# Two transformer layers with latent attention, two-map attention and feed-forward blocks

A Trainium2 kernel in Tile, and a series of changes to it. Each change is traced through the code, then its result is given.

The kernel runs 1024 tokens of width 1024 through two layers, each an attention of eight heads followed by a feed-forward block. Most operands are kept as a rounded high part and the low remainder, and products such as `mm3` sum three tensor-engine matmuls per operand pair into a one-bank PSUM tile. `attention` walks 64 pairs of head and query block: it scores blocks ahead of use, transposes finished probabilities on the tensor engine, mixes them with the values per group of two blocks, and runs the projections listed in `fill` after each block. The vector engine drains scores with bias and row extremum, the scalar engine takes the exponential, and DRAM tiles carry attention outputs between phases. Tile derives the semaphores from the program order of reads and writes and hands out slots per tag; `behind` adds a few ordering edges.

## The inputs

The reference program's inputs, by name, type and shape:

~~~text
x: float32 [1, 1024, 1024]
mla_w_in: float32 [1, 1024, 704]
mla_g_q: float32 [1, 384]
mla_g_kv: float32 [1, 256]
mla_w_uq: float32 [1, 384, 1536]
mla_w_ukv: float32 [1, 256, 2048]
mla_w_o: float32 [1, 1024, 1024]
diff_w_in: float32 [1, 1024, 3072]
diff_lam_q1: float32 [1, 64]
diff_lam_k1: float32 [1, 64]
diff_lam_q2: float32 [1, 64]
diff_lam_k2: float32 [1, 64]
diff_g_sub: float32 [1, 128]
diff_w_o: float32 [1, 1024, 1024]
ln_mix_g: float32 [2, 1024]
ln_mix_b: float32 [2, 1024]
ffn_w_gu: float32 [2, 1024, 5632]
ffn_w_down: float32 [2, 2816, 1024]
ln_ffn_g: float32 [2, 1024]
ln_ffn_b: float32 [2, 1024]
~~~

## The kernel

This version passes the check below. Parts that the changes do not touch are left out, as marked.

~~~python
import itertools
import math
from contextlib import ExitStack
import concourse.bass as bass
import concourse.tile as tile
from concourse import mybir
from concourse._compat import with_exitstack
F32 = mybir.dt.float32
F32R = mybir.dt.float32r
AF = mybir.ActivationFunctionType
ALU = mybir.AluOpType
PSUM = bass.MemoryType.PSUM
DRAM = bass.MemoryType.DRAM
P = 128
S = 1024
D = 1024
NTB = S // P
KD = D // P
H = 8
RQ = 384
RKV = 256
NQ = RQ // P
NKV = RKV // P
ROPE = 64
DFF = 2816
NFF = DFF // P
ALPHA = 4.0 ** 0.25
LN_EPS = 1e-5
RMS_EPS = 1e-6
MLA_SCALE = float(192.0 ** -0.5)
LAMBDA_INIT = 0.8 - 0.6 * math.exp(-0.3)
BIGF = 3.0e38
PS_BUFS = (4, 2, 2)
PS_BUFS_A = (2, 3, 3)
PS_BUFS_B = (3, 2, 2, 1)
LAG = 5
LINE = (
# ... lines 38 to 40 left out
LAST_ORDER = (6, 7, 4, 5, 2, 3, 0, 1)
# ... lines 42 to 74 left out
):
    nc = tc.nc
    V, A, G, T = nc.vector, nc.scalar, nc.gpsimd, nc.tensor
    cp = ctx.enter_context(tc.tile_pool(name="cp", bufs=1, side="right"))
    cst = cp.tile([P, 48], F32, tag="cst", name="cst")
    ones = cp.tile([P, P], F32R, tag="ones", name="ones")
    ident = cp.tile([P, P], F32, tag="ident", name="ident")
    cp.tile([P, 200], F32, tag="edge", name="edge")
    sp = ctx.enter_context(tc.tile_pool(name="sp", bufs=8))
    base = ctx.enter_context(tc.tile_pool(name="base", bufs=1))
    base.tile([P, 48], F32, tag="pad", name="pad")
    wp = ctx.enter_context(tc.tile_pool(name="wp", bufs=3))
    big = ctx.enter_context(tc.tile_pool(name="big", bufs=6))
    ps, ps_bufs, ps_stack = None, None, None
    def banks(name, bufs):
        nonlocal ps, ps_bufs, ps_stack
        if ps_stack is not None:
            ps_stack.close()
        ps_stack, ps_bufs = ExitStack(), bufs
        ps = ps_stack.enter_context(tc.tile_pool(name=name, bufs=1, space=PSUM, reuse_waits="tile"))
    banks("ps0", PS_BUFS_A)
    dr = ctx.enter_context(tc.tile_pool(name="dr", bufs=1, space=DRAM))
    mhalf = cst[:, 0:2]
    V.memset(mhalf, -0.5)
    mean = wp.tile([P, P], F32, tag="wr", name="mean", bufs=2)
    V.memset(mean, 1.0 / P)
    idle = ps.tile([P, 512], F32, tag="s", bufs=PS_BUFS_A[0], name="idle")
# ... lines 102 to 105 left out
    def f32(t):
        return t.bitcast(F32)
    def big_tile(name, dt=F32R):
        return big.tile([P, 2, 1024], dt, tag="big", name=name)
    def ps_s(name):
        return ps.tile([P, 512], F32, tag="s", bufs=ps_bufs[0], name=name)
    def ps_m(name):
        return ps.tile([P, 512], F32, tag="m", bufs=ps_bufs[1], name=name)
    def ps_t(name):
        return ps.tile([P, 512], F32, tag="t", bufs=ps_bufs[2], name=name)
    def ps_o(name):
        return ps.tile([P, 512], F32, tag="o", bufs=ps_bufs[3], name=name) if len(ps_bufs) > 3 else ps_m(name)
    def small(name, n=1, tag="small", bufs=22):
        return sp.tile([P, 2], F32, tag=tag, name=name, bufs=bufs)[:, :n]
    def load_w(src, cols, name, hi=None, lo=None, eng=None, raw=None, ins=False):
        if raw is None:
            raw = wp.tile([P, 1024], F32, tag="wr", bufs=2, name=f"r_{name}")
        ends["load"] = nc.sync.dma_start(raw[:, :cols], src).ins
        if hi is None:
            hi = wp.tile([P, 1024], F32R, tag="wh", name=f"h_{name}")
            lo = wp.tile([P, 1024], F32R, tag="wl", name=f"l_{name}")
        ends["hi"] = A.copy(hi[:, :cols], raw[:, :cols]).ins
        j = (eng or G).tensor_tensor(lo[:, :cols], raw[:, :cols], f32(hi[:, :cols]), ALU.subtract)
        ends["low"] = j.ins
        return (hi, j.ins) if ins else (hi, lo)
    def mm3(ps_out, pairs):
        n = len(pairs)
        for i, (lh, ll, rh, rl) in enumerate(pairs):
            T.matmul(ps_out, lh, rh, start=(i == 0), stop=False)
            T.matmul(ps_out, lh, rl, start=False, stop=False)
            T.matmul(ps_out, ll, rh, start=False, stop=(i == n - 1))
    def tr(ps_out, in_):
        return T.transpose(ps_out, in_, ident).ins
    def bcast_row(pool, src, n, name, tag, queue=None):
        t = pool.tile([P, n], F32, tag=tag, name=name, bufs=1)
        ends.setdefault("rows", []).append((queue or nc.gpsimd).dma_start(t, src.partition_broadcast(P)).ins)
        return t
    def behind(i, j):
        tc.add_manual_dep(
            i, j.name,
            mybir.DependencyInfo(mybir.DependencyClass.NoSync, mybir.DependencyReason.DATA),
            reason="kept in program order",
        )
    def layer_norm(z, sums, junk, y, g, b, name, dst, n=1):
        nmu, ssq, ve, rs = (
            small(f"{t}_{name}", 2, t if n > 1 else "small", 4 if n > 1 else 22) for t in ("nmu", "ssq", "ve", "rs")
# ... lines 152 to 182 left out
    def new_xT(pool, name):
        t = {
            (p, hf): pool.tile([P, KD, 512], F32R, tag=f"xT{p}{hf}", name=f"xT{p}{hf}_{name}")
            for hf in range(2) for p in range(2)
        }
        return [[t[p, hf] for hf in range(2)] for p in range(2)]
    ends = {}
    def softmax_block(lp, q_pass, s_bias, i, scale, name, sm=None):
        n = (i + 1) * P
        nb = 1 if n <= 512 else 2
        w = n // nb
        l = lp.tile([P, 1024], F32, tag="l", name=f"l_{name}")
        mx = BIGF
        for b in range(nb):
            s = ps_s(f"s_{name}_{b}")
            ks = slice(b * w, (b + 1) * w)
            for j, (lh, rh) in enumerate(q_pass):
                T.matmul(s[:, :w], lh, rh[:, ks], start=(j == 0), stop=(j == len(q_pass) - 1))
            bv = s_bias[:, 896 - P * i + b * w:896 - P * i + (b + 1) * w]
            m = small(f"mx_{name}_{b}")
            V.tensor_tensor_reduce(l[:, ks], s[:, :w], bv, -scale, mx, ALU.add, ALU.min, m)
            mx = m
        whole = sm is None
        if whole:
            sm = small(f"sm_{name}")
        ends["exp"] = A.activation(l[:, :n], l[:, :n], AF.Exp, bias=mx, scale=-1.0, accum_out=sm).ins
        if not whole:
            return l
        r = small(f"r_{name}")
        V.reciprocal(r, sm)
        return l, r
    def transpose_block(ptp, pts, l, i, name):
        qc = (i % 2) * P
        for jq in range(i // 4 + 1):
            nj = min(4, i + 1 - 4 * jq)
            pt = ps_t(f"pt_{name}_{jq}")
            for jj in range(nj):
                j = 4 * jq + jj
                tr(pt[:, jj * P:(jj + 1) * P], l[:, j * P:(j + 1) * P])
            for jp in range(2 * jq, 2 * jq + (nj + 1) // 2):
                n = min(2, i + 1 - 2 * jp)
                if i % 2 == 0:
                    pts[jp] = tuple(
                        ptp.tile([P, 2, 256], F32R, tag=f"pt{c}", name=f"pt{c}_{name}_{jp}") for c in "hl"
                    )
                src = pt[:, (jp % 2) * 256:(jp % 2) * 256 + n * P].rearrange("p (j q) -> p j q", j=n)
                hv, lv = (t[:, :n, qc:qc + P] for t in pts[jp])
                ends["pth"] = A.copy(hv, src).ins
                ends["ptl"] = V.tensor_tensor(lv, src, f32(hv), ALU.subtract).ins
    def pv_group(pts, g, v_of, name):
        po = ps_o(f"o_{name}")
        nj = 2 * g + 2
        for j in range(nj):
            hi, lo = pts[j // 2]
            vh, vl = v_of(j)
            c = slice(P, 256) if j == nj - 1 else slice(0, 256)
            first, last = j == 0, j == nj - 1
            for a, b, st, sp_ in ((vh, hi, first, False), (vh, lo, False, False), (vl, hi, False, last)):
                T.matmul(po[:, c], a, b[:, j % 2, c], start=st, stop=sp_, skip_group_check=True)
        return po
    def attention(score, turn, mix, fill, la, hp):
        blocks = [(h, i) for h in range(H - 1) for i in range(NTB)] + [(H - 1, i) for i in LAST_ORDER]
        for fn in fill.get(-1, ()):
            fn()
        for b in range(la):
            score(*blocks[b])
        for b, (h, i) in enumerate(blocks):
            if b and i % 2 == 0:
                mix(blocks[b - 1][0], blocks[b - 1][1] // 2)
            if b + la < len(blocks):
                with tc.high_priority(hp[0]):
                    score(*blocks[b + la])
            with tc.high_priority(hp[1]):
                turn(h, i)
            for fn in fill.get(b, ()):
                fn()
        mix(blocks[-1][0], blocks[-1][1] // 2)
    def out_proj(side, w_o, o_dram, x_src, x_dst, lng, lnb, xo):
        with tc.tile_pool(name="op0", bufs=2, side=side, reuse_waits="tile") as pool:
# ... lines 262 to 264 left out
            for h in range(H):
                dst = ()
                if h in (0, 1, 2, 3, 7):
                    t = big_tile(f"wo0_{h}")
                    dst = (t[:, 0], t[:, 1])
                elif h == 6:
                    t = pool.tile([P, 2, D], F32R, tag=f"wo{h}", name=f"wo0_{h}", bufs=1)
# ... lines 272 to 275 left out
                raw = wp.tile([P, 1024], F32, tag="wr", bufs=2, name=f"r_wo0_{h}")
# ... lines 277 to 282 left out
            for tb in LAST_ORDER:
                nm = f"a0_{tb}"
                of = pool.tile([P, H, P], F32, tag="of", name=f"of_{nm}", bufs=2)
                src = o_dram[tb // 2][:, :, (tb % 2) * P:(tb % 2) * P + P]
                nc.sync.dma_start(of, src.rearrange("h p q -> p h q"))
                ot = pool.tile([P, 2, D], F32R, tag="oh", name=f"oh_{nm}").rearrange("p a (h q) -> p a h q", h=H)
# ... lines 289 to 299 left out
                zy = pool.tile([P, 2, D], F32, tag="zy", name=f"zy_{nm}")
# ... lines 301 to 319 left out
    class OutProj:
        HEADS = H - 2
        def __init__(self, side, w_dr, o_dram, o_here, x_src, x_dst, scale):
            self.st = ExitStack()
            self.pool = self.st.enter_context(tc.tile_pool(name="op1", bufs=2, side=side, reuse_waits="tile"))
# ... lines 325 to 329 left out
            for h in range(H):
                if h < self.HEADS:
                    t = self.pool.tile([P, 2, D], F32, tag=f"wo{h}", name=f"wo1_{h}", bufs=1)
# ... lines 333 to 335 left out
                else:
                    t = [wp.tile([P, D], F32, tag=f"w{p}", name=f"w{p}o1_{h}") for p in "hl"]
# ... lines 338 to 340 left out
        def turned(self, tb, after=None):
# ... lines 342 to 344 left out
            of = (wp if k < 4 else self.pool).tile(
# ... lines 346 to 349 left out
            if tb == LAST_ORDER[0]:
                hl = [wp.tile([P, D], F32R, tag=f"w{p}", name=f"o{p}_{nm}") for p in "hl"]
            else:
                if first:
                    t = self.pool.tile([P, 2, D], F32R, tag="oh", name=f"oh_{nm}", bufs=1)
# ... lines 355 to 359 left out
        def of(self, tb):
            nm = f"a1_{tb}"
            k = LAST_ORDER.index(tb)
            first = k < 2
            if tb not in self.oh:
                self.turned(tb)
            if first:
                self.z[tb] = self.pool.tile([P, D], F32, tag=f"z{tb}", name=f"z_{nm}", bufs=1)
            elif k % 2 == 0:
                self.pair = big_tile(f"z_{nm}", F32)
            if not first:
                self.z[tb] = self.pair[:, k % 2]
            nc.sync.dma_start(self.z[tb], self.x_src[tb * P:(tb + 1) * P, :])
            self.sums[tb] = small(f"sum_{nm}", 2)
        def split(self, tb, hs, o, after=None):
            oh, ol = (t[:, hs] for t in self.oh[tb])
            i = A.activation(oh, o, AF.Copy, scale=self.scale).ins
            if after is not None:
                behind(i, after)
            V.scalar_tensor_tensor(ol, o, self.scale, f32(oh), ALU.mult, ALU.subtract)
        def product(self, tb, nh, heads, stop):
            if (tb, nh) not in self.m:
                where = ps_t if (nh and tb not in LAST_ORDER[:2]) or (tb, heads[0]) == (LAST_ORDER[1], self.HEADS) else ps_m
                self.m[tb, nh] = where(f"zp_a1_{tb}_{nh}_{heads[0]}")
            m, c = self.m[tb, nh], slice(nh * 512, nh * 512 + 512)
            oh, ol = self.oh[tb]
            start = heads[0] in (0, self.HEADS) and not (heads[0] and tb not in LAST_ORDER[:2])
            for h in heads:
                for a, w in ((oh, 0), (oh, 1), (ol, 0)):
                    T.matmul(
                        m, a[:, h, :], self.wo[h][w][:, c], start=(start and h == heads[0] and a is oh and w == 0),
                        stop=(stop and h == heads[-1] and a is ol), skip_group_check=True,
                    )
        def added(self, tb, nh, scale, last):
            z, c = self.z[tb], slice(nh * 512, nh * 512 + 512)
            kw = {"accum_out": self.sums[tb][:, nh:nh + 1]} if last else {}
            V.scalar_tensor_tensor(z[:, c], z[:, c], scale, self.m[tb, nh], ALU.mult, ALU.add, **kw)
        def early(self, tb, heads):
            for nh in range(2):
                self.product(tb, nh, heads, heads[-1] == self.HEADS - 1)
            if heads[-1] == self.HEADS - 1:
                for nh in range(2):
                    self.added(tb, nh, ALPHA, False)
                    del self.m[tb, nh]
        def late(self, tb):
            self.split(tb, slice(self.HEADS, H), self.o_here(tb))
            first = tb in LAST_ORDER[:2]
            for nh in range(2):
                self.product(tb, nh, range(self.HEADS if first else 0, H), True)
                self.added(tb, nh, 1.0 if first else ALPHA, True)
# ... lines 410 to 450 left out
    def new_x(pools, name):
        xo = {}
        for kh in range(2):
            xo[kh, 0] = [
                pools[0].tile([P, 4, 512], F32R, tag=f"x{p}{kh}", name=f"x{p}{kh}_{name}", bufs=1) for p in "hl"
            ]
        for tag, pool, keys in (("ra", pools[1], ((1, 0), (1, 1))), ("rb", pools[2], ((0, 0), (0, 1)))):
            for kh, th in keys:
                xo["r", kh, th] = pool.tile([P, 4, 512], F32, tag=tag, name=f"xr{kh}{th}_{name}", bufs=2)
        return xo
    def split(dst, src, eng):
        hi, lo = dst
        A.copy(hi, src)
        return eng.tensor_tensor(lo, src, f32(hi), ALU.subtract).ins
    turns = {"op": 0}
    def op_unit(src, eng, name, tags=("wh", "wl"), pool=None):
        tag = tags[turns["op"] % len(tags)]
        turns["op"] += 1
        where = wp if tag in ("wh", "wl") else pool
        t = where.tile([P, 2, 512], F32R, tag=tag, name=f"op_{name}", bufs=6 if pool is where else 3)
        turns["hi"] = A.copy(t[:, 0], src).ins
        turns["last"] = eng.tensor_tensor(t[:, 1], src, f32(t[:, 0]), ALU.subtract).ins
        return t
    def swap(side):
        return "left" if side == "right" else "right"
    def ffn(side, xo, xst, pending, layer, x_src, x_dst, lng, lnb, next_x, spare=()):
        nm = f"f{layer}"
        groups = ((0, 4), (4, 8), (8, 10), (10, 11))
        h_dr = [dr.tile([7, P, b - a, 512], F32, name=f"h_dr{layer}_{a}") for a, b in groups]
        xst[2].close()
        st = ExitStack()
        pool = st.enter_context(tc.tile_pool(name=f"ff{layer}", bufs=1, side=side, reuse_waits="tile"))
        pool4 = st.enter_context(tc.tile_pool(name=f"ft{layer}", bufs=1, side=swap(side), reuse_waits="tile"))
# ... lines 484 to 487 left out
        pg_dr = dr.tile([npre // 2, P, 4, 512], F32, name=f"pg_dr{layer}")
        def p1g0(n):
            t, i = (tmp[n], 2) if n in tmp and n > 1 else (pg[n // 2], 2 * (n % 2))
            return t[:, i], t[:, i + 1]
        def product(n, o, w, x, first, pr="9"):
            for k in range(4):
                kc = slice(k * P, (k + 1) * P)
                for a, b in ((0, 0), (0, 1), (1, 0)):
                    i = T.matmul(
                        o, w[:, a, kc], x[b][:, k, :], start=(first and k == 0 and (a, b) == (0, 0)),
                        stop=(k == 3 and a == 1), skip_group_check=True,
                    ).ins
                    if (n >= 20 or (n, pr) in ((19, "5"), (19, "4"))) and k == 0 and (a, b) == (0, 0) and "product" in ends:
                        behind(i, ends["product"])
            ends["product"] = i
        def load(n):
            if n in r or n >= NFF:
                return
            r[n] = big_tile(f"gr{layer}_{n}", F32).rearrange("p a (b c) -> p (a b) c", b=2)
            nc.sync.dma_start(r[n], w_gu[layer, order[n]])
        def load_pre(n, eng):
            if n % 2 == 0:
                pg[n // 2] = big_tile(f"pg{layer}_{n}", F32).rearrange("p a (b c) -> p (a b) c", b=2)
            t = wp.tile([P, 2, 512], F32, tag="wr", name=f"gp{layer}_{n}", bufs=2)
            nc.sync.dma_start(t, w_gu[layer, order[n], :, :2])
            for i, pr in enumerate("12"):
                ops[n, pr] = op_unit(t[:, i], eng, f"gp{layer}_{n}_{pr}")
                if layer and n == 3:
                    behind(turns["hi"], ends["p1"])
        begun, summed, allowed = set(), [], []
        def formed(*args):
            i = V.tensor_tensor(*args).ins
            if allowed:
                behind(i, allowed[-1])
        def prepare(n, pr):
# ... lines 523 to 536 left out
            if pr == "7":
                s3 = wp.tile([P, 2, 512], F32, tag="wr", name=f"s3_{layer}_{n}", bufs=2)[:, 0]
# ... lines 539 to 545 left out
        def added_up(*args):
            summed.append(V.tensor_tensor(*args).ins)
# ... lines 548 to 592 left out
        def new_tmp(n):
            if n == NFF - 1:
                tmp[n] = big_tile(f"tmp{layer}_{n}", F32).rearrange("p a (b c) -> p (a b) c", b=2)
                return
            tmp[n] = pool_a.tile([P, 4, 512], F32, tag="ra", name=f"tmp{layer}_{n}", bufs=2)
            if 1 < n < npre:
                nc.sync.dma_start(tmp[n][:, 2:4], pg_dr[n // 2][:, 2 * (n % 2):2 * (n % 2) + 2])
# ... lines 600 to 617 left out
        def gates(n):
            for pr in "12":
                for i in (n, n + 1):
                    consume(i, pr)
            if n:
                nc.sync.dma_start(pg_dr[n // 2], pg[n // 2])
# ... lines 624 to 635 left out
        for key, where in (("t2", pool), ("t1", pool), ("b22", pool), ("t3", pool), ("t4", pool4)):
            xs[key] = [
                where.tile([P, 4, 512], F32R, tag=f"{key}{p}", name=f"{key}{p}_{nm}") for p in "hl"
            ]
        def part(key, k, src, eng):
            split([t[:, k] for t in xs[key]], src[:, k], eng)
        stream = [(n, pr) for n in range(2) for pr in "53"]
# ... lines 643 to 679 left out
        pool = st.enter_context(tc.tile_pool(name=f"fd{layer}", bufs=1, side=side, reuse_waits="tile"))
        stx = ExitStack()
        poolh = stx.enter_context(tc.tile_pool(name=f"fh{layer}", bufs=2, side=swap(side), reuse_waits="tile"))
        poolx = stx.enter_context(tc.tile_pool(name=f"fx{layer}", bufs=1, side=swap(side), reuse_waits="tile"))
# ... lines 684 to 687 left out
        tt = {
            j: poolx.tile([P, 2, 512], F32, tag=f"tt{j}", name=f"tt{layer}_{j}")
            for j in (range(11) if swap(side) == "left" else reversed(range(11)))
        }
        chain, in_order, banks_read, w_low = [], [], [], []
        def load_down(dst, src):
            i = nc.sync.dma_start(dst, src).ins
            if in_order or len(chain) == 5:
                behind(i, chain[-1])
            chain.append(i)
        def from_h(s, name, tags=tags, late=False):
            for gi, (j0, j1) in enumerate(thirds):
                r = poolh.tile([P, 4, 512], F32, tag="rawh", name=f"rh{layer}_{name}_{gi}")
# ... lines 701 to 703 left out
                for j in range(j0, j1):
# ... lines 705 to 709 left out
                    yield t
        def w_block(kh, cs, name):
            for gi, (j0, j1) in enumerate(thirds):
                r = big_tile(f"rw{layer}_{name}_{gi}", F32).rearrange("p a (b c) -> p (a b) c", b=2)
                src = w_dn[layer, 11 * kh + j0:11 * kh + j1, :, cs].rearrange("f p c -> p f c")
                load_down(r[:, :j1 - j0], src)
                for j in range(j0, j1):
                    yield r[:, j - j0]
        def unit(src, name, eng=G, tags=tags):
            return op_unit(src, eng, f"w{layer}_{name}", tags, pool)
        def b11():
            for j in range(11):
                load_down(tt[j][:, 0], w_dn[layer, j, :, 0:512])
                yield unit(tt[j][:, 0], f"b11_{j}", V if j < early else G)
        def t1():
            for j in range(11):
                load_down(tt[j][:, 1], w_dn[layer, j, :, 512:1024])
                V.tensor_tensor(tt[j][:, 0], tt[j][:, 1], tt[j][:, 0], ALU.subtract)
                yield unit(tt[j][:, 0], f"t1_{j}")
        def t2():
            for j, r in enumerate(w_block(1, hi_half, "t2")):
                for i in range(2):
                    behind(V.tensor_tensor(tt[j][:, i], r, tt[j][:, i], ALU.subtract).ins, turns["h"])
                yield unit(tt[j][:, 0], f"t2_{j}")
        def t3():
            for j in range(11):
                yield unit(tt[j][:, 1], f"t3_{j}")
        def block(kh, cs, name):
            for j, r in enumerate(w_block(kh, cs, name)):
                yield unit(r, f"{name}_{j}")
        def t4():
            def subtracted():
                for j, r in enumerate(w_block(1, lo_half, "t4")):
                    i = V.tensor_tensor(r, r, tt[j][:, 0], ALU.subtract).ins
                    if j > 1:
                        behind(i, banks_read[-1] if j == 2 or next_x is not None else turns["last"])
                    yield r, i
# ... lines 747 to 751 left out
            for j in range(11):
                r = ready[j][0]
                t = poolx.tile([P, 2, 512], F32R, tag=f"tt{j}", name=f"wt4{layer}_{j}")
# ... lines 755 to 761 left out
        def step(o, h, w, tb, first, last):
            c = slice(tb * P, (tb + 1) * P)
            return [
                T.matmul(
                    o, h[:, a, c], w[:, b_], start=(first and (a, b_) == (0, 0)), stop=(last and a == 1),
                    skip_group_check=True,
                ).ins for a, b_ in ((0, 0), (0, 1), (1, 0))
            ]
        def whole(o, hs, ws, first):
            for j, (h, w) in enumerate(zip(hs, ws)):
                for tb in range(4):
                    step(o[tb], h, w, tb, first and j == 0, j == 10)
        def rows(half, tb):
            return tb + 4 - 4 * half
        def added(half, cs, o, tb, acc=None, scale=1.0):
            n = rows(half, tb)
            banks_read.append(V.scalar_tensor_tensor(
                z[n][:, cs], z[n][:, cs], scale, o, ALU.mult, ALU.add,
                **({} if acc is None else {"accum_out": sums[n][:, acc:acc + 1]}),
            ).ins)
        def finish(tb, junk, y=None):
            y = z[tb] if y is None else y
            return layer_norm(z[tb], sums[tb], junk, y, g, b, f"{nm}_{tb}", x_dst[tb * P:(tb + 1) * P, :],
                              2 if next_x is None and tb < 4 else 1)
        def accumulators(name, tag):
            if tag == "x":
                return [ps_s(f"d{name}{layer}_{t}") for t in range(4)]
            return [(ps_m if t < 2 else ps_t)(f"d{name}{layer}_{t}") for t in range(4)]
# ... lines 790 to 806 left out
        for tb in range(4):
            z[tb] = pool.tile([P, D], F32, tag="zd", name=f"z{layer}_{tb}", bufs=4)
        for tb in range(4, 8):
            z[tb] = pool.tile([P, D], F32, tag="zu", name=f"z{layer}_{tb}", bufs=4)
# ... lines 811 to 842 left out
        def last(t, y):
            added(1, lo_half, y4[t], t, 0)
            finish(t, [y4[t], y4[t]], y)
            ended[t] = [banks_read[-1]] + ends["ln"]
# ... lines 847 to 866 left out
        else:
# ... lines 868 to 877 left out
            junk = wp.tile([P, 2, 512], F32, tag="wr", name=f"junk_{nm}", bufs=2)
# ... lines 879 to 893 left out
    o_dr = [[dr.tile([H, P, 256], F32, name=f"o_dr{l}_{g}") for g in range(4)] for l in range(2)]
    wo_dr = [dr.tile([P, 2, D], F32, name=f"wo_dr{h}") for h in range(H)]
    xs_dr = [dr.tile([S, D], F32, name=f"xs_dr{l}") for l in range(3)]
    lat4 = [[big_tile(f"c{p}{hf}").rearrange("p a (b t) -> p (a b) t", b=2) for hf in range(2)] for p in range(2)]
    ast = ExitStack()
    krp = ast.enter_context(tc.tile_pool(name="krp", bufs=1))
    lat2 = [big_tile("ck_hi"), krp.tile([P, 2, S], F32R, tag="cklo", name="ck_lo")]
    kr1, kr2 = lat2[0][:, 1], lat2[1][:, 1]
    def lat(p, k, t0, n):
        if k < 4:
            return lat4[p][t0 // 512][:, k, t0 % 512:t0 % 512 + n]
        return lat2[p][:, 0, t0:t0 + n]
    early = ast.enter_context(tc.tile_pool(name="a1e", bufs=1))
    ba, cos, sin = (early.tile([P, S], F32, tag=n, name=n) for n in ("ba", "cos", "sin"))
    with tc.tile_pool(name="a0", bufs=2, side="right") as pool:
        xs, win = {}, []
        def load_x(tb, k0=0, k1=KD, queue=None):
            if tb not in xs:
                xs[tb] = [
                    pool.tile([P, D], dt, tag=tag, name=f"{tag}_{tb}", bufs=2 if tag == "x" else 3)
                    for dt, tag in ((F32, "x"), (F32R, "xh"), (F32R, "xl"))
                ]
            c = slice(k0 * P, k1 * P)
            xt, xh, xl = (t[:, c] for t in xs[tb])
            ends["x", tb] = (queue or nc.sync).dma_start(xt, xt_in[tb, :, c]).ins
            ends["xh"] = A.copy(xh, xt).ins
            V.tensor_tensor(xl, xt, f32(xh), ALU.subtract)
        def load_w_in(k, n=1):
            hi = pool.tile([P, 704], F32R, tag=f"wih{k}", name=f"wih{k}", bufs=1)
            lo = pool.tile([P, 704], F32R, tag=f"wil{k}", name=f"wil{k}", bufs=1)
            raw = pool.tile([P, 704], F32, tag="wraw", name=f"wraw{k}", bufs=5)
# ... lines 925 to 944 left out
        kt = pool.tile([P, NTB, P], F32, tag="kt", name="kt", bufs=1)
# ... lines 946 to 962 left out
        def latents(tb, hq, hk):
            junk = pool.tile([P, 384], F32, tag="junk", name=f"junk{tb}")
# ... lines 965 to 972 left out
            cn = pool.tile([P, 768], F32, tag="cn", name=f"cn{tb}")
            ra = pool.tile([P, 64], F32, tag="ra", name=f"ra{tb}")
            rb = pool.tile([P, 64], F32, tag="rb", name=f"rb{tb}")
# ... lines 976 to 1004 left out
    def constants():
        nc.gpsimd.dma_start(gs, g_sub)
        V.tensor_scalar(gs, gs, 1.0 - LAMBDA_INIT, None, ALU.mult)
        t = wp.tile([P, 5, 64], F32, tag="wr", name="lv", bufs=2)
        for i, src in enumerate((lam_q1, lam_k1, lam_q2, lam_k2)):
            nc.gpsimd.dma_start(t[:, i], src.partition_broadcast(P))
        dots = t[:, 4, :2]
        for i in range(2):
            V.tensor_tensor(t[:, 2 * i], t[:, 2 * i], t[:, 2 * i + 1], ALU.mult)
            V.tensor_reduce(dots[:, i:i + 1], t[:, 2 * i], mybir.AxisListType.X, ALU.add)
        A.activation(dots, dots, AF.Exp)
        V.tensor_tensor(nlam, dots[:, 1:2], dots[:, 0:1], ALU.subtract)
        V.tensor_scalar(nlam, nlam, -LAMBDA_INIT, None, ALU.add)
    with ast as st:
        pool = st.enter_context(tc.tile_pool(name="a1", bufs=2, reuse_waits="tile"))
        vp = st.enter_context(tc.tile_pool(name="a1v", bufs=12, side="right", reuse_waits="tile"))
        lp = st.enter_context(tc.tile_pool(name="a1l", bufs=4, side="right", reuse_waits="tile"))
        ptp = st.enter_context(tc.tile_pool(name="a1p", bufs=5, side="right", reuse_waits="tile"))
        for t, src in ((cos, c_cos), (sin, c_sin), (ba, c_bias_a)):
            behind(nc.sync.dma_start(t, src).ins, ends["win"])
        vt, qr, qn, kn, wts, lt, pts = {}, {}, {}, {}, {}, {}, {}
        def q_rope(pr, hf):
            if hf == 0:
# ... lines 1028 to 1031 left out
            t0 = hf * 512
            hs = slice(t0, t0 + 512)
            m = ps_m(f"qr{pr}_{hf}")
            mm3(m, [(wh[:, k * P:k * P + P], wl[:, k * P:k * P + P], lat(0, k, t0, 512), lat(1, k, t0, 512))
                    for k in range(NQ)])
            ra = early.tile([P, 512], F32, tag="qra", name=f"qra{pr}_{hf}")
            rb = early.tile([P, 512], F32, tag="qrb", name=f"qrb{pr}_{hf}")
            V.tensor_tensor(ra, m, cos[:, hs], ALU.mult)
            for a, b in ((0, 32), (32, 0), (64, 96), (96, 64)):
                V.tensor_tensor(rb[a:a + 32, :], m[b:b + 32, :], sin[b:b + 32, hs], ALU.mult)
            G.tensor_tensor(ra, ra, rb, ALU.add)
            q0 = pool.tile([P, 512], F32R, tag="qr0", name=f"qr0_{pr}_{hf}", bufs=3)
            q1 = pool.tile([P, 512], F32R, tag="qr1", name=f"qr1_{pr}_{hf}", bufs=3)
# ... lines 1045 to 1050 left out
        def values(pr, tb):
# ... lines 1052 to 1058 left out
            vh = vp.tile([P, 256], F32R, tag="vh", name=f"vh{pr}_{tb}")
            vl = vp.tile([P, 256], F32R, tag="vl", name=f"vl{pr}_{tb}")
# ... lines 1061 to 1063 left out
        def q_nope(h, hf):
# ... lines 1065 to 1073 left out
            qh = pool.tile([P, 512], F32R, tag="qh", name=f"qh{h}_{hf}", bufs=3)
            ql = pool.tile([P, 512], F32R, tag="ql", name=f"ql{h}_{hf}", bufs=3)
# ... lines 1076 to 1078 left out
        def k_nope(h, hf):
            wh, wl = wts["h", h]
            if hf == 0:
                kn[h] = tuple(pool.tile([P, S], F32R, tag=f"kn{p}", name=f"kn{p}_{h}") for p in range(2))
            kh, kl = kn[h]
            t0 = hf * 512
            hs = slice(t0, t0 + 512)
            m = ps_m(f"kn{h}_{hf}")
            mm3(m, [(wh[:, (3 + k) * P:(4 + k) * P], wl[:, (3 + k) * P:(4 + k) * P],
                     lat(0, NQ + k, t0, 512), lat(1, NQ + k, t0, 512)) for k in range(NKV)])
            A.copy(kh[:, hs], m)
            V.tensor_tensor(kl[:, hs], m, f32(kh[:, hs]), ALU.subtract)
        def score_a(h, i):
            hf, c = i // 4, slice((i % 4) * P, (i % 4) * P + P)
            (qh, ql), (kh, kl), qq = qn[h, hf], kn[h], qr[h, hf]
            l, r = softmax_block(
                lp,
                [(qh[:, c], kh), (qh[:, c], kl), (ql[:, c], kh), (qq[:, c], kr1), (qq[:, c], kr2)],
                ba, i, MLA_SCALE, f"a{h}_{i}",
            )
            n = (i + 1) * P
            ends["norm"] = G.tensor_scalar(l[:, :n], l[:, :n], r, 1.0, ALU.mult, ALU.mult).ins
            lt[h, i] = l
        def turn_a(h, i):
            transpose_block(ptp, pts.setdefault((h, i // 2), {}), lt.pop((h, i)), i, f"a{h}_{i}")
        def mix_a(h, g):
            hc = slice((h % 2) * P, (h % 2) * P + P)
            po = pv_group(pts.pop((h, g)), g, lambda j: tuple(v[:, hc] for v in vt[h // 2, j]), f"a{h}_{g}")
            ob = vp.tile([P, 256], F32, tag="ob", name=f"ob{h}_{g}", bufs=2)
            A.copy(ob, po[:, :256])
            nc.sync.dma_start(o_dr[0][g][h], ob)
        fill = {}
        def at(slot, fn, *args):
            fill.setdefault(slot, []).append(lambda: fn(*args))
        for fn, args in ((q_rope, (0, 0)), (q_nope, (0, 0)), (k_nope, (0, 0))):
            at(-1, fn, *args)
        for slot, tbs in ((0, (0, 1)), (2, (2, 3)), (3, (4, 5)), (4, (6, 7))):
            for tb in tbs:
                at(slot, values, 0, tb)
        at(0, q_rope, 0, 1)
        at(0, q_nope, 0, 1)
        at(1, k_nope, 0, 1)
        for h in range(1, H):
            b = 8 * (h - 1)
            if h % 2 == 0:
# ... lines 1124 to 1126 left out
                at(b + 7, q_rope, h // 2, 1)
            at(b + 1, q_nope, h, 0)
            at(b + 2, k_nope, h, 0)
            at(b + (6 if h < H - 1 else 4), q_nope, h, 1)
            at(b + (7 if h < H - 1 else 5), k_nope, h, 1)
        at(12, constants)
        attention(score_a, turn_a, mix_a, fill, 2, (0, 0))
    banks("ps2", PS_BUFS)
    def x_pools(name, side):
        stacks = [ExitStack() for _ in range(3)]
        pools = [
            x.enter_context(tc.tile_pool(name=f"{n}{name}", bufs=1, side=side, reuse_waits="tile"))
            for x, n in zip(stacks, ("xo", "xa", "xb"))
        ]
        return new_x(pools, name), stacks + [pools[1]]
    xst, wts = ExitStack(), {}
    def next_x():
        pool = xst.enter_context(tc.tile_pool(name="xp0", bufs=1, side="right", reuse_waits="tile"))
        wts["v", 0] = [load_w(w_b_v[0, kh], 1024, f"wbv0_{kh}") for kh in range(2)]
        return new_xT(pool, "f0")
    xo, stacks = x_pools("m0", "right")
    pending = out_proj("left", w_o_a, o_dr[0], x, xs_dr[0], ln_mix_g[0], ln_mix_b[0], xo)
    def split_wo(h, c):
        cs = slice(c * 512, c * 512 + 512)
        raw = wp.tile([P, 1024], F32, tag="wr", name=f"pwo{h}_{c}", bufs=2)[:, :512]
        nc.sync.dma_start(raw, w_o_b[h][:, cs])
        nc.sync.dma_start(wo_dr[h][:, :, cs], f32(op_unit(raw, V, f"pwo{h}_{c}")))
    xT, rest, normed = ffn(
        "left", xo, stacks, pending, 0, xs_dr[0], xs_dr[1], ln_ffn_g[0], ln_ffn_b[0], next_x,
        [lambda h=h, c=c: split_wo(h, c) for h in range(H) for c in range(2)],
    )
    banks("ps3", PS_BUFS_B)
    with ExitStack() as st:
        lp = st.enter_context(tc.tile_pool(name="b1l", bufs=5, reuse_waits="tile"))
        pool = st.enter_context(tc.tile_pool(name="b1", bufs=2, reuse_waits="tile"))
        ptp = st.enter_context(tc.tile_pool(name="b1p", bufs=4, reuse_waits="tile"))
        bb = pool.tile([P, S], F32, tag="bb", name="bb", bufs=1)
        nc.sync.dma_start(bb, c_bias_b)
        vt, lt, pts, sqs, q_slot = {}, {}, {}, {}, {}
        qt = [big_tile(f"bq{j}") for j in range(2)]
        kt = [big_tile(f"bk{j}") for j in range(2)]
        ob = big_tile("bo", F32)
        q_hi = [qt[0][:, 0], qt[0][:, 1], qt[1][:, 0]]
        q_lo = [qt[1][:, 1]] + [pool.tile([P, S], F32R, tag=f"ql{j}", name=f"ql{j}", bufs=1) for j in range(2)]
        for ql in q_lo:
            for mp in range(2):
                b = slice(64 - mp * 64, 128 - mp * 64)
                z = bb[b, :512]
                i = G.tensor_tensor(ql[b, mp * 512:mp * 512 + 512], z, z, ALU.subtract).ins
                behind(i, normed[-1][2])
        def values_b(pr, tb):
            if ("v", pr) not in wts:
                wts["v", pr] = [load_w(w_b_v[pr, kh], 1024, f"wbv{pr}_{kh}") for kh in range(2)]
            w = wts["v", pr]
            hf, c = tb // 4, slice((tb % 4) * P, (tb % 4) * P + P)
            m = ps_m(f"bv{pr}_{tb}")
            mm3(m[:, :256], [
                (xT[0][hf][:, k, c], xT[1][hf][:, k, c],
                 w[k // 4][0][:, (k % 4) * 256:(k % 4) * 256 + 256],
                 w[k // 4][1][:, (k % 4) * 256:(k % 4) * 256 + 256])
                for k in range(KD)
            ])
            vh = pool.tile([P, 256], F32R, tag="vh", name=f"bvh{pr}_{tb}", bufs=10)
            vl = pool.tile([P, 256], F32R, tag="vl", name=f"bvl{pr}_{tb}", bufs=10)
            i = A.copy(vh, m[:, :256])
            j = V.tensor_tensor(vl, m[:, :256], f32(vh), ALU.subtract)
            vt[pr, tb] = (vh, vl)
            return i.ins, j.ins
        def proj_b(h, which, hf):
            if (which, h) not in wts:
                wts[which, h] = load_w(w_b_qk[h, which], 1024, f"wb{h}_{which}", eng=V if (h, which) == (0, 0) else None)
                if (h, which) == (0, 0):
                    behind(ends["low"], normed[2][1])
            wh, wl = wts[which, h]
            hs = slice(hf * 512, hf * 512 + 512)
            m = ps_m(f"bp{h}_{which}_{hf}")
            mm3(m, [(wh[:, k * P:k * P + P], wl[:, k * P:k * P + P], xT[0][hf][:, k, :], xT[1][hf][:, k, :])
                    for k in range(KD)])
            sc = float(2.0 ** (h + 1) / 8.0)
            if which == 0:
                j = 2 * h + (hf if h < H - 1 else 1 - hf)
                q2, ql = q_slot[h, hf] = q_hi[j % 3], q_lo[j % 3]
                for mp in range(2):
                    a = slice(mp * 64, mp * 64 + 64)
                    b = slice(64 - mp * 64, 128 - mp * 64)
                    qh = q2[:, mp * 512:mp * 512 + 512]
                    A.activation(qh[a], m[a, :], AF.Copy, scale=sc)
                    V.scalar_tensor_tensor(
                        ql[a, mp * 512:mp * 512 + 512], m[a, :], sc, f32(qh[a]), ALU.mult, ALU.subtract
                    )
                    nc.gpsimd.dma_start(qh[b], qh[a])
            else:
                for mp in range(2):
                    a = slice(mp * 64, mp * 64 + 64)
                    b = slice(64 - mp * 64, 128 - mp * 64)
                    k = kt[h % 2][:, mp]
                    i = A.copy(k[a, hs], m[a, :]).ins
                    if (h, hf, mp) == (H - 1, 0, 1):
                        behind(ends["exp"], i)
                        ends["key"] = i
                    V.tensor_tensor(k[b, hs], m[a, :], f32(k[a, hs]), ALU.subtract)
        def score_b(h, i):
            c = slice((i % 4) * P, (i % 4) * P + P)
            n = (i + 1) * P
            (q2, ql), k = q_slot[h, i // 4], kt[h % 2]
            sm, r = small(f"smb{h}_{i}", 2), small(f"rb{h}_{i}", 2)
            l0, l1 = [
                softmax_block(
                    lp,
                    [(t[:, m * 512:m * 512 + 512][:, c], k[:, m]) for t in (q2, ql)],
                    bb, i, float(2.0 ** -(h + 1)), f"b{h}_{i}_{m}", sm[:, m:m + 1],
                )
                for m in range(2)
            ]
            V.reciprocal(r, sm)
            G.tensor_scalar(l1[:, :n], l1[:, :n], r[:, 1:2], nlam, ALU.mult, ALU.mult)
            V.scalar_tensor_tensor(l0[:, :n], l0[:, :n], r[:, 0:1], l1[:, :n], ALU.mult, ALU.add)
            lt[h, i] = l0
        def turn_b(h, i):
            transpose_block(ptp, pts.setdefault((h, i // 2), {}), lt.pop((h, i)), i, f"b{h}_{i}")
        def mix_b(h, g):
            hc = slice((h % 2) * P, (h % 2) * P + P)
            po = pv_group(pts.pop((h, g)), g, lambda j: tuple(v[:, hc] for v in vt[h // 2, j]), f"b{h}_{g}")
            V.tensor_copy(o_rows(h, g), po[:, :256])
        def o_rows(h, g, n=1):
            return ob[:, h % 2, g * 256:(g + n) * 256]
        def last_rows(tb):
            return ob[:, :, tb * P:(tb + 1) * P]
        def norm_b(h, g0=0, g1=4):
            t = lp.tile([P, S], F32, tag="l", name=f"sq{h}_{g0}")
            u = big_tile(f"sqr{h}_{g0}")
            sqs[h, g0] = []
            for g in range(g0, g1, 2):
# ... lines 1260 to 1282 left out
        def at(slot, fn, *args):
            fill.setdefault(slot, []).append(lambda: fn(*args))
        def table():
            tc.keep_in_program_order(A.add_instruction(mybir.InstLoadActFuncSet(
                name=nc.get_next_instruction_name(), act_func_set_id=6, engine=mybir.EngineType.Activation)))
        def first_values():
            for tb in range(4, 8):
                out_of_banks = values_b(0, tb)
                if tb < 7:
                    for i, j in zip(normed[tb - 3], out_of_banks):
                        behind(i, j)
# ... lines 1294 to 1320 left out
        def begin_out():
            xst.close()
            proj.append(OutProj("right", wo_dr, o_dr[1], last_rows, xs_dr[1], xs_dr[2], gs))
# ... lines 1324 to 1339 left out
def kernel(**inputs):
# ... lines 1341 to 1345 left out
    def cc(v):
        return np.ascontiguousarray(v)
# ... lines 1348 to 1409 left out
    for name, v in arrays.items():
        v = cc(v)
        dram[f"in_{name}"] = v
        args.append(nc.dram_tensor(f"in_{name}", v.shape, mybir.dt.from_np(v.dtype), kind="ExternalInput").ap())
    args.append(nc.dram_tensor("out_0_dram", (S, D), F32, kind="ExternalOutput").ap())
# ... lines 1415 to 1419 left out
~~~

## The check

Each version is built for the chip and then run in the instruction-level simulator with its race detector on. The run must end, and the outputs must be finite and agree with the reference within bounds. A version can fail by a data race (a PSUM bank conflict among them), a semaphore race, a deadlock, NaN or inf, wrong values, a read of memory that it has not written, or a refusal by the build. The simulator fills memory that was never written with NaN and refuses most reads of bytes that still belong to an earlier tile. Tile gives a tile its slot at its first write; tiles of one tag take their slots in the order in which the code first writes them, while other ready work may be reordered; a deadlock over slots is found when the kernel is built.

## Change 1, to the kernel above

~~~diff
--- before.py
+++ after.py
@@ -7,6 +7,7 @@
 from concourse._compat import with_exitstack
 F32 = mybir.dt.float32
 F32R = mybir.dt.float32r
+F16 = mybir.dt.float16
 AF = mybir.ActivationFunctionType
 ALU = mybir.AluOpType
 PSUM = bass.MemoryType.PSUM
@@ -32,6 +33,8 @@
 BIGF = 3.0e38
 PS_BUFS = (4, 2, 2)
 PS_BUFS_A = (2, 3, 3)
+PS_BUFS_A1 = (3, 3, 0, 2)
+PSCALE = float(2 ** 15)
 PS_BUFS_B = (3, 2, 2, 1)
 LAG = 5
 LINE = (
@@ -229,24 +232,45 @@
                 hv, lv = (t[:, :n, qc:qc + P] for t in pts[jp])
                 ends["pth"] = A.copy(hv, src).ins
                 ends["ptl"] = V.tensor_tensor(lv, src, f32(hv), ALU.subtract).ins
+    def turn_by_dma(dst, src, i):
+        n = 2 * (i + 1)
+        t = dst.rearrange("p (n q) -> p n q", q=P)[:, :n]
+        nc.sync.dma_start_transpose(t, src[:, :n * P])
+        return t.rearrange("p (a j) q -> p a j q", a=2)
+    def operands(ptp, pts, t, i, name):
+        qc = (i % 2) * P
+        for jp in range(i // 2 + 1):
+            n = min(2, i + 1 - 2 * jp)
+            if i % 2 == 0:
+                x = ptp.tile([P, 2, 2, 256], F32R, tag="pt", name=f"pt_{name}_{jp}")
+                pts[jp] = (x[:, 0], x[:, 1], x)
+            dst, src = pts[jp][2][:, :, :n, qc:qc + P], t[:, :, 2 * jp:2 * jp + n]
+            if jp in (1, 2):
+                G.tensor_copy(dst, src)
+            else:
+                ends["pth"] = A.copy(dst, src).ins
     def pv_group(pts, g, v_of, name):
         po = ps_o(f"o_{name}")
         nj = 2 * g + 2
         for j in range(nj):
-            hi, lo = pts[j // 2]
+            hi, lo = pts[j // 2][:2]
             vh, vl = v_of(j)
             c = slice(P, 256) if j == nj - 1 else slice(0, 256)
             first, last = j == 0, j == nj - 1
             for a, b, st, sp_ in ((vh, hi, first, False), (vh, lo, False, False), (vl, hi, False, last)):
                 T.matmul(po[:, c], a, b[:, j % 2, c], start=st, stop=sp_, skip_group_check=True)
         return po
-    def attention(score, turn, mix, fill, la, hp):
+    def attention(score, turn, mix, fill, la, hp, send=None):
         blocks = [(h, i) for h in range(H - 1) for i in range(NTB)] + [(H - 1, i) for i in LAST_ORDER]
         for fn in fill.get(-1, ()):
             fn()
         for b in range(la):
             score(*blocks[b])
+        if send:
+            send(*blocks[0])
         for b, (h, i) in enumerate(blocks):
+            if send and b + 1 < len(blocks):
+                send(*blocks[b + 1])
             if b and i % 2 == 0:
                 mix(blocks[b - 1][0], blocks[b - 1][1] // 2)
             if b + la < len(blocks):
@@ -1015,11 +1039,13 @@
         A.activation(dots, dots, AF.Exp)
         V.tensor_tensor(nlam, dots[:, 1:2], dots[:, 0:1], ALU.subtract)
         V.tensor_scalar(nlam, nlam, -LAMBDA_INIT, None, ALU.add)
+    banks("ps1", PS_BUFS_A1)
     with ast as st:
         pool = st.enter_context(tc.tile_pool(name="a1", bufs=2, reuse_waits="tile"))
         vp = st.enter_context(tc.tile_pool(name="a1v", bufs=12, side="right", reuse_waits="tile"))
-        lp = st.enter_context(tc.tile_pool(name="a1l", bufs=4, side="right", reuse_waits="tile"))
-        ptp = st.enter_context(tc.tile_pool(name="a1p", bufs=5, side="right", reuse_waits="tile"))
+        lp = st.enter_context(tc.tile_pool(name="a1l", bufs=3, side="right", reuse_waits="tile"))
+        ptp = st.enter_context(tc.tile_pool(name="a1p", bufs=4, side="right", reuse_waits="tile"))
+        hp = st.enter_context(tc.tile_pool(name="a1h", bufs=1, side="right", reuse_waits="tile"))
         for t, src in ((cos, c_cos), (sin, c_sin), (ba, c_bias_a)):
             behind(nc.sync.dma_start(t, src).ins, ends["win"])
         vt, qr, qn, kn, wts, lt, pts = {}, {}, {}, {}, {}, {}, {}
@@ -1097,16 +1123,24 @@
                 ba, i, MLA_SCALE, f"a{h}_{i}",
             )
             n = (i + 1) * P
-            ends["norm"] = G.tensor_scalar(l[:, :n], l[:, :n], r, 1.0, ALU.mult, ALU.mult).ins
-            lt[h, i] = l
+            r2 = small(f"r2a{h}_{i}")
+            V.tensor_scalar(r2, r, PSCALE, None, ALU.mult)
+            t = hp.tile([P, 2 * S], F16, tag="h16", name=f"h16_{h}_{i}", bufs=2)
+            ends["norm"] = G.tensor_scalar(t[:, :n], l[:, :n], r2, 1.0, ALU.mult, ALU.mult).ins
+            ends["ptl"] = V.scalar_tensor_tensor(
+                t[:, n:2 * n], l[:, :n], r2, t[:, :n], ALU.mult, ALU.subtract).ins
+            lt[h, i] = t
+        def send_a(h, i):
+            t = hp.tile([P, 2 * S], F16, tag="t16", name=f"t16_{h}_{i}", bufs=3)
+            lt[h, i] = turn_by_dma(t, lt[h, i], i)
         def turn_a(h, i):
-            transpose_block(ptp, pts.setdefault((h, i // 2), {}), lt.pop((h, i)), i, f"a{h}_{i}")
+            operands(ptp, pts.setdefault((h, i // 2), {}), lt.pop((h, i)), i, f"a{h}_{i}")
         def mix_a(h, g):
             hc = slice((h % 2) * P, (h % 2) * P + P)
             po = pv_group(pts.pop((h, g)), g, lambda j: tuple(v[:, hc] for v in vt[h // 2, j]), f"a{h}_{g}")
             ob = vp.tile([P, 256], F32, tag="ob", name=f"ob{h}_{g}", bufs=2)
-            A.copy(ob, po[:, :256])
-            nc.sync.dma_start(o_dr[0][g][h], ob)
+            A.activation(ob, po[:, :256], AF.Copy, scale=1.0 / PSCALE)
+            nc.scalar.dma_start(o_dr[0][g][h], ob)
         fill = {}
         def at(slot, fn, *args):
             fill.setdefault(slot, []).append(lambda: fn(*args))
@@ -1130,7 +1164,7 @@
             at(b + (6 if h < H - 1 else 4), q_nope, h, 1)
             at(b + (7 if h < H - 1 else 5), k_nope, h, 1)
         at(12, constants)
-        attention(score_a, turn_a, mix_a, fill, 2, (0, 0))
+        attention(score_a, turn_a, mix_a, fill, 3, (0, 0), send_a)
     banks("ps2", PS_BUFS)
     def x_pools(name, side):
         stacks = [ExitStack() for _ in range(3)]
~~~

In the first attention, the change replaces the tensor-engine transposes of the probabilities by DMA transposes of scaled fp16 high and low parts, with new PSUM and SBUF pools and a lookahead of three. Two things are to be checked: whether the two `h16` slots can be freed when three `score_a` calls precede the first `send_a`, and whether `turn_by_dma` and `operands` deliver both parts in the order `pv_group` reads.

`h16` has two slots, and `score_a(0, 2)` writes a third tile before the code reaches `send(*blocks[0])`. That transpose goes through `nc.sync`, reads only the finished tile of block 0 and writes `t16`, which has three free slots. Nothing it needs waits on the third tile, so a slot comes free. `score_a` leaves the high part in columns 0 to n and the low part in n to 2n; `turn_by_dma` turns 2(i+1) blocks, `a=2` separates the parts, and `operands` fills `x[:, 0]` and `x[:, 1]`, which `pv_group` unpacks as `hi, lo`. Both places hold.

`k_nope(0, 0)` writes columns 0 to 511 of `kn[0]`; the rest comes from `at(1, k_nope, 0, 1)`. In each trip `score(*blocks[b + la])` precedes `fill.get(b, ())`. With `la` = 3, trip 1 scores block (0, 4): n = 640, w = 320, and its second pass reads keys 320 to 639.

Columns 512 to 639 are thus read before their write in program order, so no dependency delays the matmul, and the bytes are unwritten or still belong to an earlier tile. Block (7, 6) repeats this in trip 53, much later.

Verdict: it reads memory that it has not written, or goes out of bounds.

Result: the version read memory that it had not written, or went out of bounds.

~~~text
RuntimeError: Attempt to read data for sbuf tensor kn0_0_962 (id: 138) accessed memory that's potentially conflicting with
  - xh_7_791 (line 937, id: 117)
~~~

## Change 2, to the kernel above

~~~diff
--- before.py
+++ after.py
@@ -1163,17 +1163,11 @@
         bb = pool.tile([P, S], F32, tag="bb", name="bb", bufs=1)
         nc.sync.dma_start(bb, c_bias_b)
         vt, lt, pts, sqs, q_slot = {}, {}, {}, {}, {}
-        qt = [big_tile(f"bq{j}") for j in range(2)]
         kt = [big_tile(f"bk{j}") for j in range(2)]
         ob = big_tile("bo", F32)
-        q_hi = [qt[0][:, 0], qt[0][:, 1], qt[1][:, 0]]
-        q_lo = [qt[1][:, 1]] + [pool.tile([P, S], F32R, tag=f"ql{j}", name=f"ql{j}", bufs=1) for j in range(2)]
-        for ql in q_lo:
-            for mp in range(2):
-                b = slice(64 - mp * 64, 128 - mp * 64)
-                z = bb[b, :512]
-                i = G.tensor_tensor(ql[b, mp * 512:mp * 512 + 512], z, z, ALU.subtract).ins
-                behind(i, normed[-1][2])
+        qt = big_tile("bq").rearrange("p a (b c) -> p (a b) c", b=2)
+        q2 = pool.tile([P, 2, 512], F32R, tag="bq2", name="bq2", bufs=1)
+        q_ring = [(qt[:, 0], qt[:, 1]), (qt[:, 2], qt[:, 3]), (q2[:, 0], q2[:, 1])]
         def values_b(pr, tb):
             if ("v", pr) not in wts:
                 wts["v", pr] = [load_w(w_b_v[pr, kh], 1024, f"wbv{pr}_{kh}") for kh in range(2)]
@@ -1205,39 +1199,43 @@
             sc = float(2.0 ** (h + 1) / 8.0)
             if which == 0:
                 j = 2 * h + (hf if h < H - 1 else 1 - hf)
-                q2, ql = q_slot[h, hf] = q_hi[j % 3], q_lo[j % 3]
-                for mp in range(2):
-                    a = slice(mp * 64, mp * 64 + 64)
-                    b = slice(64 - mp * 64, 128 - mp * 64)
-                    qh = q2[:, mp * 512:mp * 512 + 512]
-                    A.activation(qh[a], m[a, :], AF.Copy, scale=sc)
-                    V.scalar_tensor_tensor(
-                        ql[a, mp * 512:mp * 512 + 512], m[a, :], sc, f32(qh[a]), ALU.mult, ALU.subtract
-                    )
-                    nc.gpsimd.dma_start(qh[b], qh[a])
+                qh, ql = q_slot[h, hf] = q_ring[j % 3]
+                A.activation(qh, m, AF.Copy, scale=sc)
+                V.scalar_tensor_tensor(ql, m, sc, f32(qh), ALU.mult, ALU.subtract)
             else:
-                for mp in range(2):
-                    a = slice(mp * 64, mp * 64 + 64)
-                    b = slice(64 - mp * 64, 128 - mp * 64)
-                    k = kt[h % 2][:, mp]
-                    i = A.copy(k[a, hs], m[a, :]).ins
-                    if (h, hf, mp) == (H - 1, 0, 1):
-                        behind(ends["exp"], i)
-                        ends["key"] = i
-                    V.tensor_tensor(k[b, hs], m[a, :], f32(k[a, hs]), ALU.subtract)
+                kh, kl = (kt[h % 2][:, p, hs] for p in range(2))
+                i = A.copy(kh, m).ins
+                if (h, hf) == (H - 1, 0):
+                    behind(ends["exp"], i)
+                    ends["key"] = i
+                V.tensor_tensor(kl, m, f32(kh), ALU.subtract)
         def score_b(h, i):
             c = slice((i % 4) * P, (i % 4) * P + P)
             n = (i + 1) * P
-            (q2, ql), k = q_slot[h, i // 4], kt[h % 2]
+            (qh, ql), k = q_slot[h, i // 4], kt[h % 2]
             sm, r = small(f"smb{h}_{i}", 2), small(f"rb{h}_{i}", 2)
-            l0, l1 = [
-                softmax_block(
-                    lp,
-                    [(t[:, m * 512:m * 512 + 512][:, c], k[:, m]) for t in (q2, ql)],
-                    bb, i, float(2.0 ** -(h + 1)), f"b{h}_{i}_{m}", sm[:, m:m + 1],
-                )
-                for m in range(2)
-            ]
+            halves = (slice(0, 64), slice(64, 128))
+            ls, mx = [lp.tile([P, 1024], F32, tag="l", name=f"l_b{h}_{i}_{m}") for m in range(2)], [BIGF, BIGF]
+            nb = 1 if n <= 512 else 2
+            w = n // nb
+            for b in range(nb):
+                ks = slice(b * w, (b + 1) * w)
+                s = [ps_s(f"s_b{h}_{i}_{m}_{b}") for m in range(2)]
+                for j, (lh, rh) in enumerate(((qh, k[:, 0]), (qh, k[:, 1]), (ql, k[:, 0]))):
+                    for m, rows in enumerate(halves):
+                        T.matmul(s[m][:, :w], lh[rows, c], rh[rows, ks], start=(j == 0), stop=(j == 2))
+                bv = bb[:, 896 - P * i + b * w:896 - P * i + (b + 1) * w]
+                for m in range(2):
+                    x = small(f"mx_b{h}_{i}_{m}_{b}")
+                    V.tensor_tensor_reduce(
+                        ls[m][:, ks], s[m][:, :w], bv, -float(2.0 ** -(h + 1)), mx[m], ALU.add, ALU.min, x
+                    )
+                    mx[m] = x
+            for m in range(2):
+                ends["exp"] = A.activation(
+                    ls[m][:, :n], ls[m][:, :n], AF.Exp, bias=mx[m], scale=-1.0, accum_out=sm[:, m:m + 1]
+                ).ins
+            l0, l1 = ls
             V.reciprocal(r, sm)
             G.tensor_scalar(l1[:, :n], l1[:, :n], r[:, 1:2], nlam, ALU.mult, ALU.mult)
             V.scalar_tensor_tensor(l0[:, :n], l0[:, :n], r[:, 0:1], l1[:, :n], ALU.mult, ALU.add)
~~~

The change stores the second attention's queries and keys as full-height high and low parts, drops the zero fills and partition-copy DMAs, and scores each map by three 64-row matmuls. Two things are to be checked: whether the rows of `q_ring` and `kt` that `score_b` slices hold matching parts of the same map, and whether three `s` slots serve the two interleaved `ps_s` tiles of each pass.

`proj_b` gets one `m` of 128 rows, map 0 in rows 0 to 63 and map 1 in rows 64 to 127, as the removed `mp * 64` slices show. `A.activation(qh, m, AF.Copy, scale=sc)` and the subtraction into `ql` fill all 128 rows of a `q_ring` entry. Keys go the same way into `kt[h % 2][:, 0]` and `[:, 1]`. `score_b` cuts `lh` and `rh` with the same `rows`, so map m contracts its own 64 rows in three products: high by high, high by low, low by high. The old full-height pair summed these same terms, the fourth being zero. The index `j % 3` is kept.

A `ps_s` tile is 2 KiB, one bank. The Trainium skill's PSUM page says a first matmul clears written bits of its own bank only, so the two interleaved groups do not disturb each other.

A pass takes two of three slots. For n > 512 the second pass takes the third, then waits for a first-pass `V.tensor_tensor_reduce`, whose matmuls stand earlier. That reduce needs an `l` slot. A block asks for two, in the old order: `l1` is freed in `score_b` itself, `l0` by its turn, and the turns and mixes take tags `t`, `pth`, `ptl` and `o`, not `s`; the change leaves them alone.

Verdict: it passes the check.

Result: the version passed the check.

## Change 3, to the kernel above

~~~diff
--- before.py
+++ after.py
@@ -1228,16 +1228,30 @@
         def score_b(h, i):
             c = slice((i % 4) * P, (i % 4) * P + P)
             n = (i + 1) * P
-            (q2, ql), k = q_slot[h, i // 4], kt[h % 2]
+            (qh, ql), k = q_slot[h, i // 4], kt[h % 2]
             sm, r = small(f"smb{h}_{i}", 2), small(f"rb{h}_{i}", 2)
-            l0, l1 = [
-                softmax_block(
-                    lp,
-                    [(t[:, m * 512:m * 512 + 512][:, c], k[:, m]) for t in (q2, ql)],
-                    bb, i, float(2.0 ** -(h + 1)), f"b{h}_{i}_{m}", sm[:, m:m + 1],
-                )
-                for m in range(2)
-            ]
+            halves = (slice(0, 64), slice(64, 128))
+            ls, mx = [lp.tile([P, 1024], F32, tag="l", name=f"l_b{h}_{i}_{m}") for m in range(2)], [BIGF, BIGF]
+            nb = 1 if n <= 512 else 2
+            w = n // nb
+            for b in range(nb):
+                ks = slice(b * w, (b + 1) * w)
+                s = [ps_s(f"s_b{h}_{i}_{m}_{b}") for m in range(2)]
+                for j, (lh, rh) in enumerate(((qh, k[:, 0]), (qh, k[:, 1]), (ql, k[:, 0]))):
+                    for m, rows in enumerate(halves):
+                        T.matmul(s[m][:, :w], lh[rows, c], rh[rows, ks], start=(j == 0), stop=(j == 2))
+                bv = bb[:, 896 - P * i + b * w:896 - P * i + (b + 1) * w]
+                for m in range(2):
+                    x = small(f"mx_b{h}_{i}_{m}_{b}")
+                    V.tensor_tensor_reduce(
+                        ls[m][:, ks], s[m][:, :w], bv, -float(2.0 ** -(h + 1)), mx[m], ALU.add, ALU.min, x
+                    )
+                    mx[m] = x
+            for m in range(2):
+                ends["exp"] = A.activation(
+                    ls[m][:, :n], ls[m][:, :n], AF.Exp, bias=mx[m], scale=-1.0, accum_out=sm[:, m:m + 1]
+                ).ins
+            l0, l1 = ls
             V.reciprocal(r, sm)
             G.tensor_scalar(l1[:, :n], l1[:, :n], r[:, 1:2], nlam, ALU.mult, ALU.mult)
             V.scalar_tensor_tensor(l0[:, :n], l0[:, :n], r[:, 0:1], l1[:, :n], ALU.mult, ALU.add)
~~~

The change rewrites `score_b` to compute each map by three 64-row matmuls over row halves of `qh`, `ql` and `k`, leaving `proj_b` and the query and key buffers alone. Two things are to be checked: whether `qh[rows, c]` and `ql[rows, c]`, as `proj_b` fills them, hold map `m` in its row half, and whether `k[:, 0]` and `k[:, 1]` hold the high and low keys in both halves.

`proj_b` fills a query buffer of 1024 columns: map `mp` occupies columns `mp * 512` to `mp * 512 + 512`. In map 0's columns, rows 0 to 63 of `q2` hold its high part and `nc.gpsimd.dma_start(qh[b], qh[a])` copies it to rows 64 to 127; `ql` has the low part above and zeros below. `c` lies within 0 to 511, so `qh[rows, c]` for m = 1 is a copy of map 0's query, and `ql[rows, c]` is zero. Map 1's query, in columns 512 to 1023, is never read.

The key buffer is indexed by map. `k[:, 0]` holds map 0's high keys in rows 0 to 63 and its low keys in rows 64 to 127; `k[:, 1]` holds map 1's low keys above and its high keys below.

For m = 0 the middle product therefore adds map 0's query times map 1's low keys. For m = 1 the dominant product is map 0's query times map 1's high keys. All bytes read are written and finite, so both softmaxes complete, but the second weighs keys by the wrong query. `l0` combines them, and the output has wrong values.

Verdict: it gives wrong values.

Result: the version gave wrong values.

~~~text
output 0 (1, 1024, 1024): relative error 3.492e-01 (under 2e-2 is asked for); farthest at (0, 869, 320): -1.0027586221694946 for 0.9794805645942688
~~~
